# Earlier loading of two output-projection weight slabs, and a regrouped final RMS-norm tail over Activation, Vector, Pool and SP

A Trainium2 kernel in raw Bass, reviewed for correctness before it was run.

## The reference

~~~python
import math
import jax, jax.numpy as jnp
from jax import lax
import numpy as np
D_MODEL = 1024
BATCH = 1
SEQ = 1024
DEPTH = 1
CHUNK = 64
Q_BLOCK = 128
HEAD_DIM = 64
A_HEADS = 4
A_VDIM = 2 * HEAD_DIM
B_HEADS = 8
B_LEFT_CHUNKS = 8
B_BAND = (B_LEFT_CHUNKS + 1) * CHUNK
B_REL_CLIP = 128
C_HEADS = 8
T5_BUCKETS = 32
T5_MAX_DIST = 2048
N_BRANCH = 3
A_QK_W = A_HEADS * 2 * HEAD_DIM
A_V_W = A_HEADS * A_VDIM
B_W = B_HEADS * HEAD_DIM
C_W = C_HEADS * HEAD_DIM
IN_WIDTH = 2 * A_QK_W + A_V_W + 3 * B_W + 3 * C_W + C_HEADS + N_BRANCH * D_MODEL
D_FF = -(-8 * D_MODEL // (3 * 256)) * 256
RMS_EPS = 1e-6
NEG_INF = -1e30
kernel_name = "hybrid_gated_diff_band_forget_block"
def _split_points():
    widths = [A_QK_W, A_QK_W, A_V_W, B_W, B_W, B_W, C_W, C_W, C_W, C_HEADS, N_BRANCH * D_MODEL]
    pts, acc = [], 0
    for w in widths[:-1]:
        acc += w
        pts.append(acc)
    return pts
def _rmsnorm(x, g):
    xf = x.astype(jnp.float32)
    y = xf * lax.rsqrt(jnp.mean(xf * xf, axis=-1, keepdims=True) + RMS_EPS)
    return (y * g.astype(jnp.float32)).astype(x.dtype)
def _t5_bucket(rel):
    nb = T5_BUCKETS // 2
    max_exact = nb // 2
    n = jnp.abs(rel)
    nf = jnp.maximum(n, 1).astype(jnp.float32)
    large = max_exact + (jnp.log(nf / max_exact) / math.log(T5_MAX_DIST / max_exact) * (nb - max_exact)).astype(jnp.int32)
    large = jnp.minimum(large, nb - 1)
    return jnp.where(rel > 0, nb, 0) + jnp.where(n < max_exact, n, large)
def _diff_attention(q, k, v, t5_table, lam, lam_init, subln_g):
    b_, s_, h_ = q.shape[0], q.shape[1], q.shape[2]
    n_blk = s_ // Q_BLOCK
    scale = HEAD_DIM ** -0.5
    k_pos = jnp.arange(s_)
    k_chunk = k_pos // CHUNK
    qb = q.reshape(b_, n_blk, Q_BLOCK, h_, 2, HEAD_DIM).swapaxes(0, 1)
    def step(args):
        q_blk, i = args
        q_pos = i * Q_BLOCK + jnp.arange(Q_BLOCK)
        allowed = k_chunk[None, :] <= (q_pos // CHUNK)[:, None]
        bias = jnp.moveaxis(t5_table[_t5_bucket(k_pos[None, :] - q_pos[:, None])], -1, 0)
        s = jnp.einsum("bqhmd,bkhmd->bhmqk", q_blk, k).astype(jnp.float32) * scale
        s = jnp.where(allowed, s + bias.astype(jnp.float32)[None, :, None], NEG_INF)
        p = jax.nn.softmax(s, axis=-1)
        a = p[:, :, 0] - lam * p[:, :, 1]
        return jnp.einsum("bhqk,bkhe->bqhe", a.astype(v.dtype), v)
    o = lax.map(step, (qb, jnp.arange(n_blk)))
    o = o.swapaxes(0, 1).reshape(b_, s_, h_, A_VDIM)
    o = _rmsnorm(o, subln_g) * (1.0 - lam_init)
    return o.reshape(b_, s_, h_ * A_VDIM)
def _chunk_band_attention(q, k, v, rel_table):
    b_, s_, h_, d_ = q.shape
    n_chunk = s_ // CHUNK
    pad = B_LEFT_CHUNKS * CHUNK
    scale = d_ ** -0.5
    kp = jnp.pad(k, ((0, 0), (pad, 0), (0, 0), (0, 0)))
    vp = jnp.pad(v, ((0, 0), (pad, 0), (0, 0), (0, 0)))
    qi = jnp.arange(CHUNK)
    kj = jnp.arange(B_BAND)
    rel = jnp.clip((kj[None, :] - pad) - qi[:, None], -B_REL_CLIP, CHUNK - 1) + B_REL_CLIP
    bias = jnp.moveaxis(rel_table[rel], -1, 0).astype(jnp.float32)
    qc = q.reshape(b_, n_chunk, CHUNK, h_, d_).swapaxes(0, 1)
    def step(args):
        q_c, c = args
        start = c * CHUNK
        k_band = lax.dynamic_slice_in_dim(kp, start, B_BAND, axis=1)
        v_band = lax.dynamic_slice_in_dim(vp, start, B_BAND, axis=1)
        valid = (start - pad + kj) >= 0
        s = jnp.einsum("bqhd,bkhd->bhqk", q_c, k_band).astype(jnp.float32) * scale
        s = jnp.where(valid, s + bias, NEG_INF)
        p = jax.nn.softmax(s, axis=-1)
        return jnp.einsum("bhqk,bkhd->bqhd", p.astype(v.dtype), v_band)
    o = lax.map(step, (qc, jnp.arange(n_chunk)))
    return o.swapaxes(0, 1).reshape(b_, s_, h_ * d_)
def _forgetting_attention(q, k, v, log_f):
    b_, s_, h_, d_ = q.shape
    n_blk = s_ // Q_BLOCK
    scale = d_ ** -0.5
    c = jnp.cumsum(log_f, axis=1)
    c_k = c.transpose(0, 2, 1)
    k_pos = jnp.arange(s_)
    qb = q.reshape(b_, n_blk, Q_BLOCK, h_, d_).swapaxes(0, 1)
    cb = c.reshape(b_, n_blk, Q_BLOCK, h_).swapaxes(0, 1)
    def step(args):
        q_blk, c_blk, i = args
        q_pos = i * Q_BLOCK + jnp.arange(Q_BLOCK)
        causal = k_pos[None, :] <= q_pos[:, None]
        s = jnp.einsum("bqhd,bkhd->bhqk", q_blk, k).astype(jnp.float32) * scale
        s = s + c_blk.transpose(0, 2, 1)[..., None] - c_k[:, :, None, :]
        s = jnp.where(causal, s, NEG_INF)
        p = jax.nn.softmax(s, axis=-1)
        return jnp.einsum("bhqk,bkhd->bqhd", p.astype(v.dtype), v)
    o = lax.map(step, (qb, cb, jnp.arange(n_blk)))
    return o.swapaxes(0, 1).reshape(b_, s_, h_ * d_)
def setup_inputs(seed: int = 0) -> dict:
    key = jax.random.key(seed)
    ks = jax.random.split(key, 20)
    f32 = jnp.float32
    nrm = lambda k, shape, s: jax.random.normal(k, shape, f32) * s
    return {
        "x": nrm(ks[0], (BATCH, SEQ, D_MODEL), 1.0),
        "norm_mix_g": 1.0 + nrm(ks[1], (DEPTH, D_MODEL), 0.05),
        "w_in": nrm(ks[2], (DEPTH, D_MODEL, IN_WIDTH), D_MODEL ** -0.5),
        "b_forget": jax.random.uniform(ks[3], (DEPTH, C_HEADS), f32, 2.0, 6.0),
        "diff_lambda": nrm(ks[4], (DEPTH, 4, HEAD_DIM), 0.1),
        "diff_subln_g": 1.0 + nrm(ks[5], (DEPTH, A_VDIM), 0.05),
        "t5_table": nrm(ks[6], (T5_BUCKETS, A_HEADS), 0.5),
        "b_rel_table": nrm(ks[7], (DEPTH, B_REL_CLIP + CHUNK, B_HEADS), 0.5),
        "w_br_a": nrm(ks[8], (DEPTH, A_V_W, D_MODEL), A_V_W ** -0.5),
        "w_br_b": nrm(ks[9], (DEPTH, B_W, D_MODEL), B_W ** -0.5),
        "w_br_c": nrm(ks[10], (DEPTH, C_W, D_MODEL), C_W ** -0.5),
        "w_out": nrm(ks[11], (DEPTH, D_MODEL, D_MODEL), D_MODEL ** -0.5),
        "norm_ffn_g": 1.0 + nrm(ks[12], (DEPTH, D_MODEL), 0.05),
        "w_gate_up": nrm(ks[13], (DEPTH, D_MODEL, 2 * D_FF), D_MODEL ** -0.5),
        "w_down": nrm(ks[14], (DEPTH, D_FF, D_MODEL), D_FF ** -0.5),
        "final_norm_g": 1.0 + nrm(ks[15], (D_MODEL,), 0.05),
    }
def reference(x, norm_mix_g, w_in, b_forget, diff_lambda, diff_subln_g, t5_table, b_rel_table,
              w_br_a, w_br_b, w_br_c, w_out, norm_ffn_g, w_gate_up, w_down, final_norm_g):
    b_, s_, _ = x.shape
    splits = _split_points()
    for l in range(DEPTH):
        h = _rmsnorm(x, norm_mix_g[l])
        proj = h @ w_in[l]
        a_q, a_k, a_v, b_q, b_k, b_v, c_q, c_k, c_v, c_f, gates = jnp.split(proj, splits, axis=-1)
        lam_init = 0.8 - 0.6 * math.exp(-0.3 * l)
        lp = diff_lambda[l].astype(jnp.float32)
        lam = jnp.exp(jnp.sum(lp[0] * lp[1])) - jnp.exp(jnp.sum(lp[2] * lp[3])) + lam_init
        o_a = _diff_attention(a_q.reshape(b_, s_, A_HEADS, 2, HEAD_DIM),
                              a_k.reshape(b_, s_, A_HEADS, 2, HEAD_DIM),
                              a_v.reshape(b_, s_, A_HEADS, A_VDIM),
                              t5_table, lam, lam_init, diff_subln_g[l])
        o_b = _chunk_band_attention(b_q.reshape(b_, s_, B_HEADS, HEAD_DIM),
                                    b_k.reshape(b_, s_, B_HEADS, HEAD_DIM),
                                    b_v.reshape(b_, s_, B_HEADS, HEAD_DIM),
                                    b_rel_table[l])
        log_f = jax.nn.log_sigmoid((c_f + b_forget[l]).astype(jnp.float32))
        o_c = _forgetting_attention(c_q.reshape(b_, s_, C_HEADS, HEAD_DIM),
                                    c_k.reshape(b_, s_, C_HEADS, HEAD_DIM),
                                    c_v.reshape(b_, s_, C_HEADS, HEAD_DIM),
                                    log_f)
        g = jax.nn.sigmoid(gates.astype(jnp.float32)).astype(x.dtype).reshape(b_, s_, N_BRANCH, D_MODEL)
        merged = (g[:, :, 0] * (o_a @ w_br_a[l])
                  + g[:, :, 1] * (o_b @ w_br_b[l])
                  + g[:, :, 2] * (o_c @ w_br_c[l]))
        x = x + merged @ w_out[l]
        h = _rmsnorm(x, norm_ffn_g[l])
        gt, up = jnp.split(h @ w_gate_up[l], 2, axis=-1)
        x = x + (jax.nn.silu(gt) * up) @ w_down[l]
    return _rmsnorm(x, final_norm_g)
_drawn_inputs = setup_inputs
def setup_inputs(seed=0):
    import zlib
    import numpy as np
    out = dict(_drawn_inputs(seed))
    spreads = {}
    factors = {'diff_lambda': 50.801}
    for name, (base, spread) in spreads.items():
        noise = np.random.default_rng([zlib.crc32(name.encode()), seed]).standard_normal(out[name].shape)
        drawn = base * np.exp(spread * noise) if base else spread * noise
        out[name] = __import__('jax').numpy.asarray(drawn.astype(out[name].dtype))
    for name, factor in factors.items():
        out[name] = (out[name] * factor).astype(out[name].dtype)
    return out
~~~

## The kernel before

This version passed the check below.

Parts that the change does not touch are left out, as marked.

~~~python
import math
from contextlib import ExitStack
import numpy as np
import concourse.bass as bass
from concourse import mybir
F32 = mybir.dt.float32
F32R = mybir.dt.float32r
ALU = mybir.AluOpType
ACT = mybir.ActivationFunctionType
AX = mybir.AxisListType
P = 128
D = 1024
T = 1024
KT = D // P
TT = T // P
HALF = 512
CHUNK = 64
HD = 64
A_HEADS, B_HEADS, C_HEADS = 4, 8, 8
BR_W = 512
BR_COLS = 3 * BR_W
BR_K = BR_W // P
N_BRANCH = 3
FORGET_COL = N_BRANCH * BR_COLS
GATE_COL = FORGET_COL + C_HEADS
B_LEFT = 8
REL_CLIP = 128
REL_ROWS = REL_CLIP + CHUNK
T5_BUCKETS, T5_MAX = 32, 2048
D_FF = -(-8 * D // (3 * 256)) * 256
EPS = 1e-6
NEG = -1e30
LAM_INIT = 0.8 - 0.6 * math.exp(-0.3 * 0)
UNITS = 12
UPB = UNITS // N_BRANCH
STEPS = 16
GROUPS = 8
BAND_TILES = 5
A_SPAN = T
B_SPAN = BAND_TILES * P
A_VEC = A_SPAN + P - 1
B_VEC = B_SPAN + P - 1
EARLY_UNITS = 2
OUTS_EARLY = 4
LOW_K = 2
LOW_ROW = 32
# ... lines 47 to 64 left out
UNIT_CHUNKS = [chunks_through(b, STEPS - 1) for b in range(N_BRANCH)]
UNIT_OUTS = 8
assert all(c % 2 == 0 for c in UNIT_CHUNKS)
V_CHUNKS = 2
PIECE_K = 2
GROUP_PIECES = KT // PIECE_K
PIECES_BEFORE = 4
PIECES_BEFORE_V = 2
PIECES_AT = [
# ... lines 74 to 77 left out
EVAC_AT = [
# ... lines 79 to 82 left out
SPLIT_AT = [{0: 1, 2: 2, 10: 3}, {0: 1, 3: 2, 12: 3}, {0: 1, 4: 2, 8: 3}]
PROJ_BANKS = (3, 6, 1, 6, 6, 6)
LAST_PIECES_AT = [0, 1, 0, 1, 0, 1, 0, 1, 0, 1, 0, 1, 0, 1, 1, 0, 0]
LAST_EVAC_AT = {8: 0, 16: 1}
# ... lines 87 to 94 left out
def build(nc, x, norm_mix_g, w_in, b_forget, diff_lambda, diff_subln_g, t5_table, b_rel_table,
          w_br_a, w_br_b, w_br_c, w_out, norm_ffn_g, w_gate_up, w_down, final_norm_g,
          t5_onehot, rel_onehot, out):
    scratch = dict(
        vec_a=nc.dram_tensor("vec_a_scratch", (A_HEADS, A_VEC), F32, kind="Internal").ap(),
        vec_b=nc.dram_tensor("vec_b_scratch", (B_HEADS, B_VEC), F32, kind="Internal").ap(),
        bias_a=nc.dram_tensor("bias_a_scratch", (P, A_HEADS, A_VEC), F32, kind="Internal").ap(),
        bias_b=nc.dram_tensor("bias_b_scratch", (P, B_HEADS, B_VEC), F32, kind="Internal").ap(),
        neg_c=nc.dram_tensor("neg_c_scratch", (C_HEADS, T), F32, kind="Internal").ap(),
        heads_a=nc.dram_tensor("heads_a_scratch", (T, BR_W), F32, kind="Internal").ap(),
        heads_bc=nc.dram_tensor("heads_bc_scratch", (N_BRANCH - 1, UPB, P, T), F32, kind="Internal").ap(),
# ... lines 106 to 108 left out
    with ExitStack() as whole:
        sb = lambda name, shape, dt=F32: whole.enter_context(nc.sbuf_tensor(name, shape, dt))
# ... lines 111 to 121 left out
        keep["heads_stored"] = whole.enter_context(nc.semaphore("heads_stored"))
        ps = whole.enter_context(nc.psum_tensor("ps", [P, 8 * HALF], F32))
# ... lines 124 to 126 left out
        with ExitStack() as late:
            merged = late.enter_context(nc.sbuf_tensor("merged", [P, KT * T], F32))
            keep["act_hi"] = late.enter_context(nc.sbuf_tensor("act_hi", [P, BR_K, T], F32R))
            keep["act_lo"] = late.enter_context(nc.sbuf_tensor("act_lo", [P, BR_K, T], F32R))
# ... lines 131 to 138 left out
def block_norm(nc, ps, keep, scratch, x_tiles, norm_mix_g, w_in_k, b_forget, diff_lambda, diff_subln_g,
               t5_table, b_rel_table, norm_ffn_g, t5_onehot, rel_onehot):
    h_hi, h_lo = keep["h_hi"], keep["h_lo"]
    with ExitStack() as ctx:
        sb = lambda name, shape, dt=F32: ctx.enter_context(nc.sbuf_tensor(name, shape, dt))
        sem = lambda name: ctx.enter_context(nc.semaphore(name))
# ... lines 145 to 184 left out
        CUT_BANKS = (0, 1, 7, 2, 3)
        FORGET_BANK, C_BANK = 6, 4
# ... lines 187 to 482 left out
def block_attention(nc, ps, keep, scratch, w_in_k, w_br_b):
    h_hi, h_lo, ident = keep["h_hi"], keep["h_lo"], keep["ident_r"][:, :].bitcast(F32)
    with ExitStack() as ctx:
        sb = lambda name, shape, dt=F32: ctx.enter_context(nc.sbuf_tensor(name, shape, dt))
        sem = lambda name: ctx.enter_context(nc.semaphore(name))
# ... lines 488 to 493 left out
        with ExitStack() as first:
            sa = lambda name, shape, dt=F32: first.enter_context(nc.sbuf_tensor(name, shape, dt))
# ... lines 496 to 544 left out
        PART = [1, 0, 2]
        LAST_SLAB = 3 * UNITS - 1
        block = ctx.enter_context(nc.Block())
        @block.sync
        def _(sp):
# ... lines 550 to 586 left out
            for unit in range(UNITS):
# ... lines 588 to 597 left out
                elif unit + 2 == UNITS:
                    sp.wait_ge(w_split, LAST_SLAB)
                    sp.dma_start(w_raw[:, 0, :, :], w_in_k[:, :, GATE_COL + D:GATE_COL + D + P]).then_inc(w_loaded[0], 16)
                    sp.wait_ge(w_split, LAST_SLAB + 1)
                    sp.dma_start(w_raw[:, 1, 0:BR_K, :], w_br_b[0].rearrange("(k p) n -> p k n", p=P)[:, :, 0:P]).then_inc(w_loaded[1], 16)
                    sp.wait_ge(w_split, LAST_SLAB + 2)
                    sp.dma_start(w_raw[:, 0, :, :], w_in_k[:, :, GATE_COL + D + P:GATE_COL + D + 2 * P]).then_inc(w_loaded[0], 16)
            sp.wait_ge(heads_stored, 16 * UNITS)
            sp.dma_start(bias[:, 0, 0:EARLY_UNITS, :], scratch["heads_bc"][0, 0:EARLY_UNITS].rearrange("u p t -> p u t")).then_inc(heads_loaded, 16)
            store_heads(UNITS - 1)
            sp.wait_ge(heads_loaded, 16)
            sp.wait_ge(w_loaded[0], 8 * (LAST_SLAB + 1) + 32)
        @block.gpsimd
        def _(pool):
# ... lines 612 to 645 left out
        def _(act):
            def split_hi(w, slot, pair):
                act.wait_ge(w_loaded[slot], 16 * pair + 16)
                nc.scalar.activation(w_hi[:, slot, :, :], w_raw[:, slot, :, :], ACT.Copy).then_inc(w_hi_done, 1)
            def project_out(unit, g, par):
                cols, src = slice((g % 2) * HALF, (g % 2 + 1) * HALF), proj_bank(unit, g)
# ... lines 652 to 659 left out
                else:
                    nc.scalar.activation(q_st[0:HD, par, 0, cols], src[0:HD, :], ACT.Copy, scale=HD ** -0.5).then_inc(proj_hi, 1)
                    nc.scalar.activation(q_st[HD:P, par, 1, cols], src[HD:P, :], ACT.Copy, scale=HD ** -0.5).then_inc(proj_hi, 1)
            def v_hi(b, c, lc, par):
                act.wait_ge(turned, c["banks"] + (lc + 1))
# ... lines 665 to 681 left out
            def scale_probs(b, c, s):
                row = probs_of(b, s)[:, 0:tiles_of(b, place_of(b, s)[0])[1] * P]
                act.wait_ge(rinv_ready, UPB * UNIT_OUTS + STEPS * (c["unit"] - UPB) + (s + 1))
                nc.scalar.activation(row, row, ACT.Copy, scale=rinv[:, s % 4:s % 4 + 1]).then_inc(scaled[0], 1)
            def chunks_hi(b, c, s):
                done, tile = chunks_through(b, s - 1), 0
# ... lines 688 to 700 left out
            def o_low_a(c, i):
                act.wait_ge(pv_chunk, c["chunks"] + chunks_through(0, 2 * i + 1))
                act.wait_ge(rinv_ready, c["outs"] + (i + 1))
                nc.scalar.activation(o_low[:, i % 2 * P:(i % 2 + 1) * P], pv_bank[:, P:2 * P], ACT.Copy,
                                     scale=rinv[:, 2 * (i % 4):2 * (i % 4) + 1]).then_inc(o_low_ready, 1)
            def o_low_bc(c, g):
                m = g % 2
# ... lines 708 to 710 left out
            def unit_body(b, it, du, last=False):
# ... lines 712 to 720 left out
                for s in range(STEPS + 2):
# ... lines 722 to 725 left out
                    if last and s == 3:
                        act.wait_ge(w_loaded[1], 8 * LAST_SLAB + 24)
                        nc.scalar.activation(w_hi[:, 1, 0:BR_K, :], w_raw[:, 1, 0:BR_K, :], ACT.Copy).then_inc(w_hi_done, 1)
                    if not last and s in SPLIT_AT[b]:
                        j = SPLIT_AT[b][s]
# ... lines 731 to 762 left out
        def _(dve):
# ... lines 764 to 781 left out
            def v_low(b, c, lc, par):
# ... lines 783 to 786 left out
                else:
                    both = v_st[:, par, 4 * lc:4 * lc + 4, :].rearrange("p t (m x f) -> p t m x f", m=2, x=2)
                    hi, lo = (both[:, :, :, x, :] for x in range(2))
                    src = turn_bank[lc % 2].rearrange("p (t m f) -> p t m f", t=4, m=2)
                nc.vector.tensor_tensor(lo, src, hi.bitcast(F32), ALU.subtract).then_inc(turned_out, 1)
            def read_scores(b, c, s):
                i, m = place_of(b, s)
# ... lines 794 to 807 left out
                if b == 2:
                    h = 2 * c["local"] + m
                    c_q = keep["c_col"][:, i * C_HEADS + h:i * C_HEADS + h + 1]
                    dve.wait_ge(scores_read, c["step"] + (s + 1))
                    nc.vector.tensor_scalar(shift[:, col], neg_max[:, col], c_q, c_q, ALU.subtract, ALU.add).then_inc(shift_ready, 1)
            def chunks_low(b, c, s):
                done, tile = chunks_through(b, s - 1), 0
# ... lines 815 to 835 left out
            def mix_maps(c, i):
# ... lines 837 to 845 left out
                nc.vector.scalar_tensor_tensor(out=probs_a[:, q, 0:n], in0=probs_a[:, q + 1, 0:n], scalar=ratio[:, i % 2:i % 2 + 1],
                                               in1=probs_a[:, q, 0:n], op0=ALU.mult, op1=ALU.add).then_inc(mixed, 1)
            def heads_room(c):
                dve.wait_ge(heads_stored, 16 * (c["unit"] + 1))
            def o_out_a(c, i):
# ... lines 851 to 853 left out
                nc.vector.scalar_tensor_tensor(out=heads[:, i * P:(i + 1) * P], in0=pv_bank[:, 0:P],
                                               scalar=rinv[:, 2 * (i % 4):2 * (i % 4) + 1], in1=o_low[:, i % 2 * P:(i % 2 + 1) * P],
                                               op0=ALU.mult, op1=ALU.add).then_inc(o_out, 1)
            def o_out_bc(c, g):
                near = slice((g % 2) * HD, (g % 2 + 1) * HD)
# ... lines 859 to 861 left out
                nc.vector.tensor_tensor(heads[near, g // 2 * 2 * P:(g // 2 + 1) * 2 * P], pv_half(g)[near, :],
                                        o_low[near, :], ALU.add).then_inc(o_out, 1)
            def unit_body(b, it, du, project=True):
                c = counts(b, it, du) | {"par": du}
# ... lines 866 to 1043 left out
def block_merge(nc, ps, keep, scratch, merged, w_in_k, w_br, w_out):
    h_hi, h_lo, ident = keep["h_hi"], keep["h_lo"], keep["ident_r"][:, :].bitcast(F32)
    with ExitStack() as ctx:
        sb = lambda name, shape, dt=F32: ctx.enter_context(nc.sbuf_tensor(name, shape, dt))
        sem = lambda name: ctx.enter_context(nc.semaphore(name))
# ... lines 1049 to 1068 left out
        ORDER = (1, 2, 0)
        TURNS = TT
        LAST = N_BRANCH * KT - 1
# ... lines 1072 to 1088 left out
        def _(sp):
# ... lines 1090 to 1099 left out
            for b in range(N_BRANCH):
                br = w_br[ORDER[b]][0].rearrange("(k p) n -> p k n", p=P)
                def slabs(nt, q):
                    if isinstance(q, int) and q <= 1:
                        sp.sem_inc(g_loaded, 16)
                    else:
                        if not isinstance(q, int):
                            sp.wait_ge(g_split, 1)
                        sp.wait_ge(g_split, q)
                        sp.dma_start(g_raw, w_in_k[:, :, bass.ds(nt * P + (GATE_COL + ORDER[b] * D), P)]).then_inc(g_loaded, 16)
                    if isinstance(q, int) and q == 0:
                        sp.sem_inc(b_loaded, 16)
                    else:
                        if not isinstance(q, int):
                            sp.wait_ge(b_split, 1)
                        sp.wait_ge(b_split, q)
                        sp.dma_start(b_raw, br[:, :, bass.ds(nt * P, P)]).then_inc(b_loaded, 16)
                    if isinstance(q, int) and q == 1:
                        load_c_heads()
                    if isinstance(q, int) and q == KT:
                        load_a_heads()
                    if isinstance(q, int) and q == 2 * KT:
                        sp.wait_ge(staged, TURNS)
                        for n in range(2):
                            sp.dma_start(out_raw[n], out_w[n]).then_inc(out_loaded, 16)
                over_tiles(sp, b, slabs)
        @block.scalar
        def _(act):
            def gate_hi(q):
                act.wait_ge(g_loaded, 16 * q + 16)
                if not isinstance(q, int) or q:
                    act.wait_ge(gate_ready, 2 * q)
                nc.scalar.activation(g_hi, g_raw, ACT.Copy).then_inc(g_high, 1)
            def part_high(b, t):
                if b == 0 and t == 2 * EARLY_UNITS:
                    act.wait_ge(b_rest_loaded, 16)
                if b == 1 and isinstance(t, int) and t == 0:
                    act.wait_ge(c_loaded, 16 * UPB)
                nc.scalar.activation(flat(o_hi[b])[:, bass.ds(t * HALF, HALF)], o_flat[:, bass.ds(t * HALF, HALF)],
                                     ACT.Copy).then_inc(o_hi_done, 1)
            def o_high(b, t):
# ... lines 1141 to 1144 left out
                nc.scalar.activation(o_hi[b % 2][:, :, bass.ds(t * P, P)], turn_view(t), ACT.Copy,
                                     scale=keep["gain_sub"][:, :]).then_inc(o_hi_done, 1)
            def tile_body(b, nt, q):
                if isinstance(q, int) and q == 0:
# ... lines 1149 to 1157 left out
                if isinstance(q, int) and q == LAST:
                    act.wait_ge(summed, 2 * KT + 4)
                    act.wait_ge(out_loaded, 32)
                    for k in range(2):
                        nc.scalar.activation(keep["act_hi"][:, 2 + k, :], merged[:, k * T:(k + 1) * T], ACT.Copy).then_inc(m_high, 1)
# ... lines 1163 to 1175 left out
                if b == N_BRANCH - 2 and isinstance(nt, int):
                    act.wait_ge(a_loaded, 16)
                    for t in range(TT):
                        if t >= 2:
                            act.wait_ge(ssq_done, t - 1)
                        nc.scalar.activation(sq[:, t % 2, :], o_in[:, t, :], ACT.Square).then_inc(squared, 1)
                    act.wait_ge(mean_done, 1)
                    nc.scalar.activation(root[:, :], mean[:, :], ACT.Sqrt).then_inc(root_done, 1)
            act.sem_inc(g_high, 1)
            act.sem_inc(b_high, 1)
# ... lines 1186 to 1188 left out
        def _(dve):
            chained = [0]
            def link(ins):
                chained[0] += 1
                ins.then_inc(chain, 1)
                dve.wait_ge(chain, chained[0])
            def gate_low(q):
                dve.wait_ge(g_high, q + 1)
                nc.vector.tensor_tensor(g_lo, g_raw, g_hi.bitcast(F32), ALU.subtract).then_inc(g_split, 1)
            def o_low(b, t):
                dve.wait_ge(o_hi_done, t + (TURNS * b + 1))
# ... lines 1200 to 1208 left out
            def norm_heads():
                for t in range(TT):
                    dve.wait_ge(squared, t + 1)
                    nc.vector.tensor_reduce(ssq[:, t * A_HEADS:(t + 1) * A_HEADS], sq[:, t % 2, :].rearrange("p (h f) -> p h f", f=P),
                                            AX.X, ALU.add).then_inc(ssq_done, 1)
                dve.wait_ge(ssq_done, TT)
                nc.vector.tensor_scalar(mean[:, :], ssq[:, :], 1.0 / P, EPS, ALU.mult, ALU.add).then_inc(mean_done, 1)
                dve.wait_ge(mean_done, 1)
                dve.wait_ge(root_done, 1)
                newton_rstd(nc, link, rstd[:, :], mean[:, :], root[:, :], inv[:, :], tmp[:, :])
# ... lines 1219 to 1225 left out
            def tile_body(b, nt, q):
# ... lines 1227 to 1232 left out
                if not isinstance(q, int) or q:
                    dve.wait_ge(b_high, q + 1)
                    nc.vector.tensor_tensor(b_lo, b_raw, b_hi.bitcast(F32), ALU.subtract).then_inc(b_split, 1)
                if b == N_BRANCH - 1 and isinstance(nt, int) and nt == 0:
                    o_low(b, TURNS - 1)
# ... lines 1238 to 1243 left out
                for half in range(2):
# ... lines 1245 to 1249 left out
                    if b:
                        dve.wait_ge(gated, 2 * q + (half + 1))
                        nc.vector.tensor_tensor(dst, dst, prod[:, half, :], ALU.add).then_inc(summed, 1)
                if b == N_BRANCH - 2 and isinstance(nt, int):
                    norm_heads()
# ... lines 1255 to 1269 left out
        def _(pe):
# ... lines 1271 to 1276 left out
            def gate(q, halves=(0, 1)):
                pe.wait_ge(g_split, q + 1)
                for half in halves:
                    cols = slice(half * HALF, (half + 1) * HALF)
# ... lines 1281 to 1284 left out
            def tile_body(b, nt, q):
# ... lines 1286 to 1298 left out
                if isinstance(nt, int) and nt == 0:
                    pe.wait_ge(o_lo_done, TURNS * (b + 1))
                pe.wait_ge(b_split, q + 1)
                for half in range(2):
                    cols = slice(half * HALF, (half + 1) * HALF)
# ... lines 1304 to 1323 left out
def block_ffn(nc, ps, keep, merged, x_tiles, w_out, w_gate_up, w_down, final_norm_g, out):
    h_hi, h_lo, ident = keep["h_hi"], keep["h_lo"], keep["ident_r"][:, :].bitcast(F32)
    FT = D_FF // P
    PAIRS = FT // 2
    OUT_GROUPS = KT // 2
    OUTS = TT * 2
    with ExitStack() as ctx:
        sb = lambda name, shape, dt=F32: ctx.enter_context(nc.sbuf_tensor(name, shape, dt))
        sem = lambda name: ctx.enter_context(nc.semaphore(name))
# ... lines 1333 to 1342 left out
        res_loaded = [sem(f"res_loaded{t}") for t in range(TT)]
        gain_loaded = sem("gain_loaded")
        w_loaded = [sem("wf_loaded0"), sem("wf_loaded1")]
        w_hi_done, w_split = sem("wf_hi_done"), sem("wf_split4")
        m_hi, m_lo = sem("merged_hi"), sem("merged_lo")
        down_ready, added = sem("down_ready"), sem("res_added")
        squared, mean_done, root_done, scaled, turned, h2_hi, h2_lo = (sem("res_" + n) for n in
            ("squared", "mean_done", "root_done", "scaled", "turned", "h_hi", "h_lo"))
        chain = sem("res_chain")
        gate_ready, up_ready, silu_done, hid_done, hid_hi, hid_lo = (sem(n) for n in
            ("ffn_gate_ready", "ffn_up_ready", "silu_done", "hid_done", "hid_hi", "hid_lo"))
        final_done, out_stored = sem("final_done"), sem("out_stored")
        gained, half_gained, rstd_done, act_final, mean_begun = (sem(n) for n in
            ("gained", "half_gained", "last_rstd", "act_final", "mean_begun"))
        LAST_ON_ACT = 4
        gate_w = w_gate_up[0].rearrange("(k p) n -> p k n", p=P)
        out_w = w_out[0].rearrange("(k p) n -> k p n", p=P)
        down_w = w_down[0].rearrange("(k p) n -> p k n", p=P)
        out_tiles = out[0].rearrange("(t p) d -> p t d", p=P)
        G0, U0, G1, U1, D0, D1, D0_LAST, D1_LAST = range(8)
        w_hi = {kind: gu_hi[:, kind % 2, :] for kind in (G0, U0, G1, U1, D0_LAST, D1_LAST)} | {D0: down_hi[:, 0, :], D1: down_hi[:, 1, :]}
        w_lo = {kind: gu_lo[:, kind % 2, :] for kind in (G0, U0, G1, U1, D0_LAST, D1_LAST)} | {D0: down_lo[:, 0, :], D1: down_lo[:, 1, :]}
        FIRST = [(G0, 0), (U0, 0), (G1, 0), (U1, 0), (G0, 1)]
        SLABS_OUT = 2 * OUT_GROUPS
        BASE = SLABS_OUT + len(FIRST)
        assert BASE % 2 == 1
        def turn_bank(g):
# ... lines 1370 to 1376 left out
        FIRST_SLABS = [(kind, i, SLABS_OUT + n, (SLABS_OUT + n) % 2, (SLABS_OUT + n) // 2) for n, (kind, i) in enumerate(FIRST)]
        END = BASE + 6 * (PAIRS - 1) - 1
        LAST_SLABS = [(kind, PAIRS - 1, END + n, (END + n) % 2, (END + n) // 2) for n, kind in enumerate((D0_LAST, D1_LAST))]
# ... lines 1380 to 1387 left out
        def _(sp):
            def load(kind, i, number, slot):
                if not isinstance(number, int):
                    sp.wait_ge(w_split, 1)
                if not isinstance(number, int) or number >= 2:
                    sp.wait_ge(w_split, number - 1)
                if kind in (D0, D1, D0_LAST, D1_LAST):
                    src = down_w[:, bass.ds(2 * i + (kind - D0) % 2, 1), :].rearrange("p k n -> p (k n)")
                    dst = w_raw[:, slot, :]
                else:
                    col = (0 if kind in (G0, G1) else D_FF) + (P if kind in (G1, U1) else 0)
                    src = gate_w[:, :, bass.ds(2 * P * i + col, P)]
                    dst = w_raw[:, slot, :].rearrange("p (k n) -> p k n", k=KT)
                sp.dma_start(dst, src).then_inc(w_loaded[slot], 16)
            for number in range(SLABS_OUT):
                if number < 2:
                    sp.sem_inc(w_loaded[number], 16)
                else:
                    sp.wait_ge(w_split, number - 1)
                    sp.dma_start(w_raw[:, number % 2, :], out_w[number]).then_inc(w_loaded[number % 2], 16)
                if number < 4:
                    for t in (2 * number, 2 * number + 1):
                        sp.dma_start(res[:, t, :], x_tiles[:, t, :]).then_inc(res_loaded[t], 16)
                if number == 4:
                    sp.dma_start(gain, final_norm_g.rearrange("(o d) -> o d", o=1).to_broadcast([P, D])).then_inc(gain_loaded, 16)
            for kind, i, number, slot, _ in FIRST_SLABS:
                load(kind, i, number, slot)
            def pair_body(i, par, last):
                for kind, j, number, slot, _ in pair_slabs(i, last):
                    load(kind, j, number, slot)
            over_pairs(sp, pair_body)
            for kind, i, number, slot, _ in LAST_SLABS:
                load(kind, i, number, slot)
            for t in range(TT - 1):
                if t < LAST_ON_ACT:
                    sp.wait_ge(act_final, t + 1)
                else:
                    sp.wait_ge(final_done, t - LAST_ON_ACT + 1)
                sp.dma_start(out_tiles[:, t, :], res[:, t, :]).then_inc(out_stored, 16)
            sp.wait_ge(final_done, TT - LAST_ON_ACT)
            sp.dma_start(out_tiles[:, TT - 1, HALF:D], res[:, TT - 1, HALF:D]).then_inc(out_stored, 16)
            sp.wait_ge(out_stored, 16 * (TT + 1))
        @block.gpsimd
        def _(pool):
            pool.wait_ge(gain_loaded, 16)
            for t in range(LAST_ON_ACT):
                pool.wait_ge(squared, TT + t + 1)
                nc.gpsimd.tensor_tensor(res[:, t, :], res[:, t, :], gain, ALU.mult).then_inc(gained, 1)
        def slot_free(eng, kind, i):
            if kind in (D0, D1):
                eng.wait_ge(down_ready, OUTS * i + OUTS * OUT_GROUPS)
            elif kind in (D0_LAST, D1_LAST):
                eng.wait_ge(gate_ready if kind == D0_LAST else up_ready, 4 * PAIRS)
            elif kind in (G0, U0):
                if not isinstance(i, int) or i:
                    eng.wait_ge(gate_ready if kind == G0 else up_ready, 4 * i)
            else:
                eng.wait_ge(gate_ready if kind == G1 else up_ready, 4 * i + 2)
        @block.scalar
        def _(act):
            def split_hi(slab):
                kind, i, number, raw, loads = slab
                act.wait_ge(w_loaded[raw], 16 * loads + 16)
                slot_free(act, kind, i)
                nc.scalar.activation(w_hi[kind], w_raw[:, raw, :], ACT.Copy).then_inc(w_hi_done, 1)
            def silu_part(i, j):
                for half in range(2):
# ... lines 1455 to 1463 left out
            def square(t, col):
                if t >= 2:
                    act.wait_ge(squared, col - 1)
                nc.scalar.activation(junk[:, t % 2, :], res[:, t, :], ACT.Square, accum_out=ssq[:, col:col + 1]).then_inc(squared, 1)
            act.sem_inc(w_hi_done, 2)
            act.sem_inc(m_hi, 2)
            for n in range(2, 2 * OUT_GROUPS):
                act.wait_ge(w_loaded[n % 2], 16 * (n // 2 + 1))
                if n >= 4:
                    act.wait_ge(down_ready, OUTS * (n // 2 - 1))
                nc.scalar.activation(out_slab(n)[0], w_raw[:, n % 2, :], ACT.Copy).then_inc(w_hi_done, 1)
                nc.scalar.activation(h_hi[:, n, :], merged[:, n * T:(n + 1) * T], ACT.Copy).then_inc(m_hi, 1)
            split_hi(FIRST_SLABS[0])
            split_hi(FIRST_SLABS[1])
            def take_squares(tiles, norm):
                for t in tiles:
                    act.wait_ge(added, OUTS * (OUT_GROUPS - 1 if norm == 0 else OUT_GROUPS + PAIRS - 1) + 2 * t + 2)
                    if t == 0 and norm == 0:
                        act.wait_ge(m_lo, 2 * OUT_GROUPS)
                    square(t, norm * TT + t)
            def take_root(half, norm):
                c = slice(norm * TT + 4 * half, norm * TT + 4 * half + 4)
                act.wait_ge(mean_done, 2 * norm + half + 1)
                nc.scalar.activation(root[:, c], mean[:, c], ACT.Sqrt).then_inc(root_done, 1)
            def take_last_root(number, lo, hi):
                act.wait_ge(mean_done, number + 1)
                nc.scalar.activation(root[:, lo:hi], mean[:, lo:hi], ACT.Sqrt).then_inc(root_done, 1)
            def h_high(half):
                for k in range(KT):
                    g = half * KT + k
                    act.wait_ge(turned, g + 1)
                    nc.scalar.activation(h_hi[:, k, half * HALF:(half + 1) * HALF], turn_bank(g), ACT.Copy,
                                         scale=keep["gain_ffn"][:, k:k + 1]).then_inc(h2_hi, 1)
            take_squares(range(0, 4), 0)
            take_root(0, 0)
# ... lines 1499 to 1524 left out
            for slab in LAST_SLABS:
                split_hi(slab)
            def final(t, number):
                act.wait_ge(gained, t + 1)
                act.wait_ge(rstd_done, number)
                nc.scalar.activation(res[:, t, :], res[:, t, :], ACT.Copy, scale=rstd[:, TT + t:TT + t + 1]).then_inc(act_final, 1)
            def square_half(half):
                col, cols = 2 * TT - 1 + half, slice(half * HALF, (half + 1) * HALF)
                act.wait_ge(added, OUTS * (OUT_GROUPS + PAIRS - 1) + OUTS - 1 + half)
                act.wait_ge(squared, col - 1)
                nc.scalar.activation(junk[:, 1, cols], res[:, TT - 1, cols], ACT.Square, accum_out=ssq[:, col:col + 1]).then_inc(squared, 1)
            take_squares(range(0, 4), 1)
            take_root(0, 1)
            final(0, 1)
            for n, t in enumerate(range(4, 7)):
                take_squares([t], 1)
                take_last_root(3 + n, TT + t, TT + t + 1)
                final(n + 1, 1)
            square_half(0)
            square_half(1)
            take_last_root(6, 2 * TT - 1, 2 * TT)
            act.wait_ge(half_gained, 1)
            act.wait_ge(rstd_done, 2)
            nc.scalar.activation(res[:, TT - 1, 0:HALF], normed[:, 0, 0:HALF], ACT.Copy,
                                 scale=rstd[:, 2 * TT - 1:2 * TT]).then_inc(act_final, 1)
            act.wait_ge(act_final, LAST_ON_ACT + 1)
            act.dma_start(out_tiles[:, TT - 1, 0:HALF], res[:, TT - 1, 0:HALF]).then_inc(out_stored, 16)
        @block.vector
        def _(dve):
            chained = [0]
            def link(ins):
                chained[0] += 1
                ins.then_inc(chain, 1)
                dve.wait_ge(chain, chained[0])
            def split_lo(slab):
                kind, i, number, raw, _ = slab
                dve.wait_ge(w_hi_done, number + 1)
                nc.vector.tensor_tensor(w_lo[kind], w_raw[:, raw, :], w_hi[kind].bitcast(F32),
                                        ALU.subtract).then_inc(w_split, 1)
            def add_group(group, outputs=range(OUTS)):
                for o in outputs:
                    t, c = divmod(o, 2)
                    cols = slice(c * HALF, (c + 1) * HALF)
                    src = first_bank(ps, o) if isinstance(group, int) and group == 0 else bank(ps, 4 + o % 4)
                    dve.wait_ge(down_ready, OUTS * group + (o + 1))
                    nc.vector.tensor_tensor(res[:, t, cols], res[:, t, cols], src, ALU.add).then_inc(added, 1)
            def hid_part(i, par, j):
                for half in range(2):
# ... lines 1573 to 1578 left out
                for half in range(2):
# ... lines 1580 to 1582 left out
                    nc.vector.tensor_tensor(act_lo[:, 2 * par + j, cols], hid[:, half, :], act_hi[:, 2 * par + j, cols].bitcast(F32),
                                            ALU.subtract).then_inc(hid_lo, 1)
            def stats(half, norm):
                c = slice(norm * TT + 4 * half, norm * TT + 4 * half + 4)
                dve.wait_ge(squared, norm * TT + 4 * half + 4)
                nc.vector.tensor_scalar(mean[:, c], ssq[:, c], 1.0 / D, EPS, ALU.mult, ALU.add).then_inc(mean_done, 1)
                dve.wait_ge(mean_done, 2 * norm + half + 1)
                dve.wait_ge(root_done, 2 * norm + half + 1)
                newton_rstd(nc, link, rstd[:, c], mean[:, c], root[:, c], inv[:, c], tmp[:, c])
            def h_low(half, ks):
                for k in ks:
# ... lines 1594 to 1596 left out
                    nc.vector.scalar_tensor_tensor(out=h_lo[part], in0=turn_bank(g), scalar=keep["gain_ffn"][:, k:k + 1],
                                                   in1=h_hi[part].bitcast(F32), op0=ALU.mult, op1=ALU.subtract).then_inc(h2_lo, 1)
            def scale(half, tiles):
                for t in tiles:
                    if half:
# ... lines 1602 to 1606 left out
            def split_out(n):
                dve.wait_ge(w_hi_done, n + 1)
                hi, lo = out_slab(n)
                nc.vector.tensor_tensor(lo, w_raw[:, n % 2, :], hi.bitcast(F32), ALU.subtract).then_inc(w_split, 1)
            def split_merged(n):
                dve.wait_ge(m_hi, n + 1)
# ... lines 1613 to 1656 left out
                    split_lo(slabs[5])
                hid_part(i, par, 1)
            over_pairs(dve, pair_body)
            group = OUT_GROUPS + PAIRS - 2
            add_group(group, range(0, 4))
            split_lo(LAST_SLABS[0])
            add_group(group, range(4, 6))
            split_lo(LAST_SLABS[1])
            add_group(group, range(6, OUTS))
            def finish(t, cols=slice(0, D)):
                nc.vector.scalar_tensor_tensor(out=res[:, t, cols], in0=res[:, t, cols], scalar=rstd[:, TT + t:TT + t + 1],
                                               in1=gain[:, cols], op0=ALU.mult, op1=ALU.mult).then_inc(final_done, 1)
            def last_stats(number, t):
                c = slice(TT + t, TT + t + 1)
                if t < TT - 1:
                    dve.wait_ge(squared, TT + t + 1)
                    nc.vector.tensor_scalar(mean[:, c], ssq[:, c], 1.0 / D, EPS, ALU.mult, ALU.add).then_inc(mean_done, 1)
                else:
                    dve.wait_ge(squared, 2 * TT + 1)
                    nc.vector.scalar_tensor_tensor(out=mean[:, c], in0=ssq[:, 2 * TT:2 * TT + 1], scalar=1.0 / D, in1=first_mean[:, :],
                                                   op0=ALU.mult, op1=ALU.add).then_inc(mean_done, 1)
                dve.wait_ge(mean_done, number + 1)
                dve.wait_ge(root_done, number + 1)
                newton_rstd(nc, link, rstd[:, c], mean[:, c], root[:, c], inv[:, c], tmp[:, c])
            group = OUT_GROUPS + PAIRS - 1
            add_group(group, range(0, 8))
            dve.wait_ge(gain_loaded, 16)
            add_group(group, [8])
            stats(0, 1)
            dve.sem_inc(rstd_done, 1)
            for n, t in enumerate(range(4, 7)):
                add_group(group, [9 + 2 * n, 10 + 2 * n])
                last_stats(3 + n, t)
                if t < 6:
                    finish(t)
            dve.wait_ge(squared, 2 * TT)
            nc.vector.tensor_scalar(first_mean[:, :], ssq[:, 2 * TT - 1:2 * TT], 1.0 / D, EPS, ALU.mult, ALU.add).then_inc(mean_begun, 1)
            dve.wait_ge(added, OUTS * group + OUTS - 1)
            nc.vector.tensor_tensor(normed[:, 0, 0:HALF], res[:, TT - 1, 0:HALF], gain[:, 0:HALF], ALU.mult).then_inc(half_gained, 1)
            add_group(group, [15])
            finish(6)
            dve.wait_ge(mean_begun, 1)
            last_stats(6, TT - 1)
            dve.sem_inc(rstd_done, 1)
            finish(TT - 1, slice(HALF, D))
        @block.tensor
        def _(pe):
            def down(group, a, w, outputs=range(OUTS)):
                for o in outputs:
                    t, c = divmod(o, 2)
                    rows, cols = slice(t * P, (t + 1) * P), slice(c * HALF, (c + 1) * HALF)
                    if not isinstance(group, int) or group or o >= 4:
                        pe.wait_ge(added, OUTS * group + (o - 3))
                    for kk in range(2):
                        last = three_passes(nc, bank(ps, 4 + o % 4), a[kk][0][:, rows], a[kk][1][:, rows],
                                            w[kk][0][:, cols], w[kk][1][:, cols], kk == 0, kk == 1)
# ... lines 1713 to 1738 left out
            for kp in range(OUT_GROUPS):
# ... lines 1740 to 1742 left out
                if kp == 0:
                    pe.sem_inc(down_ready, OUTS_EARLY)
                    for o in range(OUTS_EARLY, OUTS):
                        if o >= 8:
                            pe.wait_ge(added, o - 7 if o < 12 else o - 3)
                        first_outputs(nc, ps, keep, o).then_inc(down_ready, 1)
                    continue
# ... lines 1750 to 1796 left out
_INS = ["x", "norm_mix_g", "w_in", "b_forget", "diff_lambda", "diff_subln_g", "t5_table", "b_rel_table",
        "w_br_a", "w_br_b", "w_br_c", "w_out", "norm_ffn_g", "w_gate_up", "w_down", "final_norm_g"]
def kernel(**inputs):
# ... lines 1800 to 1804 left out
    for name, value in data.items():
        a = np.ascontiguousarray(value)
        arrays[f"in_{name}"] = a
        args.append(nc.dram_tensor(f"in_{name}", a.shape, mybir.dt.from_np(a.dtype), kind="ExternalInput").ap())
    args.append(nc.dram_tensor("out", (1, T, D), F32, kind="ExternalOutput").ap())
# ... lines 1810 to 1813 left out
~~~

## The change

The merge block now fetches `w_out` slabs 2 and 3 into the shared raw-weight buffer as soon as its own last gate and branch slabs have been split, so the FFN block starts with four slabs already on chip. In the final norm, row tiles 0 to 4 and 6 are multiplied by the gain on Pool and scaled on Activation, while Vector finishes tiles 5 and 7. The statistics are taken in three groups (tiles 0–3, 4–5, 6–7), which shortens the chain of Newton steps and stores after the last down-projection output.

~~~diff
--- before.py
+++ after.py
@@ -1122,8 +1122,12 @@
                         sp.wait_ge(staged, TURNS)
                         for n in range(2):
                             sp.dma_start(out_raw[n], out_w[n]).then_inc(out_loaded, 16)
                 over_tiles(sp, b, slabs)
+            for n, used in ((2, g_split), (3, b_split)):
+                sp.wait_ge(used, LAST + 1)
+                sp.dma_start(keep["w_raw"][:, n % 2, :, :].rearrange("p k n -> p (k n)"), out_w[n]).then_inc(out_loaded, 16)
+            sp.wait_ge(out_loaded, 64)
         @block.scalar
         def _(act):
             def gate_hi(q):
                 act.wait_ge(g_loaded, 16 * q + 16)
@@ -1351,11 +1355,10 @@
         chain = sem("res_chain")
         gate_ready, up_ready, silu_done, hid_done, hid_hi, hid_lo = (sem(n) for n in
             ("ffn_gate_ready", "ffn_up_ready", "silu_done", "hid_done", "hid_hi", "hid_lo"))
         final_done, out_stored = sem("final_done"), sem("out_stored")
-        gained, half_gained, rstd_done, act_final, mean_begun = (sem(n) for n in
-            ("gained", "half_gained", "last_rstd", "act_final", "mean_begun"))
-        LAST_ON_ACT = 4
+        gained, rstd_done, act_final, mean_begun = (sem(n) for n in ("gained", "last_rstd", "act_final", "mean_begun"))
+        LAST_ON_ACT = 5
         gate_w = w_gate_up[0].rearrange("(k p) n -> p k n", p=P)
         out_w = w_out[0].rearrange("(k p) n -> k p n", p=P)
         down_w = w_down[0].rearrange("(k p) n -> p k n", p=P)
         out_tiles = out[0].rearrange("(t p) d -> p t d", p=P)
@@ -1399,10 +1402,10 @@
                     src = gate_w[:, :, bass.ds(2 * P * i + col, P)]
                     dst = w_raw[:, slot, :].rearrange("p (k n) -> p k n", k=KT)
                 sp.dma_start(dst, src).then_inc(w_loaded[slot], 16)
             for number in range(SLABS_OUT):
-                if number < 2:
-                    sp.sem_inc(w_loaded[number], 16)
+                if number < 4:
+                    sp.sem_inc(w_loaded[number % 2], 16)
                 else:
                     sp.wait_ge(w_split, number - 1)
                     sp.dma_start(w_raw[:, number % 2, :], out_w[number]).then_inc(w_loaded[number % 2], 16)
                 if number < 4:
@@ -1417,21 +1420,22 @@
                     load(kind, j, number, slot)
             over_pairs(sp, pair_body)
             for kind, i, number, slot, _ in LAST_SLABS:
                 load(kind, i, number, slot)
-            for t in range(TT - 1):
-                if t < LAST_ON_ACT:
-                    sp.wait_ge(act_final, t + 1)
-                else:
-                    sp.wait_ge(final_done, t - LAST_ON_ACT + 1)
+            for t in range(LAST_ON_ACT):
+                sp.wait_ge(act_final, t + 1)
                 sp.dma_start(out_tiles[:, t, :], res[:, t, :]).then_inc(out_stored, 16)
-            sp.wait_ge(final_done, TT - LAST_ON_ACT)
-            sp.dma_start(out_tiles[:, TT - 1, HALF:D], res[:, TT - 1, HALF:D]).then_inc(out_stored, 16)
+            sp.wait_ge(final_done, 1)
+            sp.dma_start(out_tiles[:, LAST_ON_ACT, :], res[:, LAST_ON_ACT, :]).then_inc(out_stored, 16)
+            for half in range(2):
+                cols = slice(half * HALF, (half + 1) * HALF)
+                sp.wait_ge(final_done, 2 + half)
+                sp.dma_start(out_tiles[:, TT - 1, cols], res[:, TT - 1, cols]).then_inc(out_stored, 16)
             sp.wait_ge(out_stored, 16 * (TT + 1))
         @block.gpsimd
         def _(pool):
             pool.wait_ge(gain_loaded, 16)
-            for t in range(LAST_ON_ACT):
+            for t in (0, 1, 2, 3, 4, 6):
                 pool.wait_ge(squared, TT + t + 1)
                 nc.gpsimd.tensor_tensor(res[:, t, :], res[:, t, :], gain, ALU.mult).then_inc(gained, 1)
         def slot_free(eng, kind, i):
             if kind in (D0, D1):
@@ -1533,23 +1537,26 @@
                 act.wait_ge(added, OUTS * (OUT_GROUPS + PAIRS - 1) + OUTS - 1 + half)
                 act.wait_ge(squared, col - 1)
                 nc.scalar.activation(junk[:, 1, cols], res[:, TT - 1, cols], ACT.Square, accum_out=ssq[:, col:col + 1]).then_inc(squared, 1)
             take_squares(range(0, 4), 1)
+            take_squares([4], 1)
             take_root(0, 1)
             final(0, 1)
-            for n, t in enumerate(range(4, 7)):
-                take_squares([t], 1)
-                take_last_root(3 + n, TT + t, TT + t + 1)
-                final(n + 1, 1)
+            take_squares([5], 1)
+            final(1, 1)
+            take_last_root(3, TT + 4, TT + 6)
+            final(2, 1)
+            take_squares([6], 1)
+            final(3, 1)
             square_half(0)
+            final(4, 2)
             square_half(1)
-            take_last_root(6, 2 * TT - 1, 2 * TT)
-            act.wait_ge(half_gained, 1)
-            act.wait_ge(rstd_done, 2)
-            nc.scalar.activation(res[:, TT - 1, 0:HALF], normed[:, 0, 0:HALF], ACT.Copy,
-                                 scale=rstd[:, 2 * TT - 1:2 * TT]).then_inc(act_final, 1)
+            take_last_root(4, TT + 6, 2 * TT)
+            act.wait_ge(gained, LAST_ON_ACT + 1)
+            act.wait_ge(rstd_done, 3)
+            nc.scalar.activation(res[:, TT - 2, :], res[:, TT - 2, :], ACT.Copy, scale=rstd[:, 2 * TT - 2:2 * TT - 1]).then_inc(act_final, 1)
             act.wait_ge(act_final, LAST_ON_ACT + 1)
-            act.dma_start(out_tiles[:, TT - 1, 0:HALF], res[:, TT - 1, 0:HALF]).then_inc(out_stored, 16)
+            act.dma_start(out_tiles[:, TT - 2, :], res[:, TT - 2, :]).then_inc(out_stored, 16)
         @block.vector
         def _(dve):
             chained = [0]
             def link(ins):
@@ -1665,40 +1672,37 @@
             add_group(group, range(6, OUTS))
             def finish(t, cols=slice(0, D)):
                 nc.vector.scalar_tensor_tensor(out=res[:, t, cols], in0=res[:, t, cols], scalar=rstd[:, TT + t:TT + t + 1],
                                                in1=gain[:, cols], op0=ALU.mult, op1=ALU.mult).then_inc(final_done, 1)
-            def last_stats(number, t):
-                c = slice(TT + t, TT + t + 1)
-                if t < TT - 1:
-                    dve.wait_ge(squared, TT + t + 1)
-                    nc.vector.tensor_scalar(mean[:, c], ssq[:, c], 1.0 / D, EPS, ALU.mult, ALU.add).then_inc(mean_done, 1)
-                else:
-                    dve.wait_ge(squared, 2 * TT + 1)
-                    nc.vector.scalar_tensor_tensor(out=mean[:, c], in0=ssq[:, 2 * TT:2 * TT + 1], scalar=1.0 / D, in1=first_mean[:, :],
-                                                   op0=ALU.mult, op1=ALU.add).then_inc(mean_done, 1)
+            def begin_stats(lo, hi):
+                dve.wait_ge(squared, hi)
+                nc.vector.tensor_scalar(mean[:, lo:hi], ssq[:, lo:hi], 1.0 / D, EPS, ALU.mult, ALU.add).then_inc(mean_done, 1)
+            def end_stats(number, lo, hi):
                 dve.wait_ge(mean_done, number + 1)
                 dve.wait_ge(root_done, number + 1)
-                newton_rstd(nc, link, rstd[:, c], mean[:, c], root[:, c], inv[:, c], tmp[:, c])
+                newton_rstd(nc, link, rstd[:, lo:hi], mean[:, lo:hi], root[:, lo:hi], inv[:, lo:hi], tmp[:, lo:hi])
+                dve.sem_inc(rstd_done, 1)
             group = OUT_GROUPS + PAIRS - 1
-            add_group(group, range(0, 8))
+            add_group(group, range(0, 10))
+            begin_stats(TT, TT + 4)
+            add_group(group, [10])
+            end_stats(2, TT, TT + 4)
+            add_group(group, [11, 12])
+            begin_stats(TT + 4, TT + 6)
+            add_group(group, [13])
+            end_stats(3, TT + 4, TT + 6)
             dve.wait_ge(gain_loaded, 16)
-            add_group(group, [8])
-            stats(0, 1)
-            dve.sem_inc(rstd_done, 1)
-            for n, t in enumerate(range(4, 7)):
-                add_group(group, [9 + 2 * n, 10 + 2 * n])
-                last_stats(3 + n, t)
-                if t < 6:
-                    finish(t)
+            add_group(group, [14, 15])
+            finish(5)
             dve.wait_ge(squared, 2 * TT)
             nc.vector.tensor_scalar(first_mean[:, :], ssq[:, 2 * TT - 1:2 * TT], 1.0 / D, EPS, ALU.mult, ALU.add).then_inc(mean_begun, 1)
-            dve.wait_ge(added, OUTS * group + OUTS - 1)
-            nc.vector.tensor_tensor(normed[:, 0, 0:HALF], res[:, TT - 1, 0:HALF], gain[:, 0:HALF], ALU.mult).then_inc(half_gained, 1)
-            add_group(group, [15])
-            finish(6)
-            dve.wait_ge(mean_begun, 1)
-            last_stats(6, TT - 1)
-            dve.sem_inc(rstd_done, 1)
+            nc.vector.tensor_scalar(mean[:, 2 * TT - 2:2 * TT - 1], ssq[:, 2 * TT - 2:2 * TT - 1], 1.0 / D, EPS, ALU.mult, ALU.add).then_inc(mean_begun, 1)
+            dve.wait_ge(squared, 2 * TT + 1)
+            dve.wait_ge(mean_begun, 2)
+            nc.vector.scalar_tensor_tensor(out=mean[:, 2 * TT - 1:2 * TT], in0=ssq[:, 2 * TT:2 * TT + 1], scalar=1.0 / D, in1=first_mean[:, :],
+                                           op0=ALU.mult, op1=ALU.add).then_inc(mean_done, 1)
+            end_stats(4, TT + 6, 2 * TT)
+            finish(TT - 1, slice(0, HALF))
             finish(TT - 1, slice(HALF, D))
         @block.tensor
         def _(pe):
             def down(group, a, w, outputs=range(OUTS)):
~~~

## The check

The check is the build for the chip, then a run in the instruction-level simulator with its race detector on. The run must end, and the outputs must be finite and agree with the reference within bounds. The ways it can end:

A. it passes
B. a data race: two accesses to the same memory (SBUF, PSUM or DRAM) that nothing orders, a PSUM bank conflict among them
C. a semaphore race: a wait that different increments can meet, or an increment or clear that is not ordered with a wait and can change what the wait sees
D. deadlock or hang: instructions wait on each other for ever, whether the build finds the cycle, the simulator stops, or the run times out
E. NaN or inf turns up in an output or on the way
F. wrong values: finite, but they differ from the reference by more than the check allows
G. a read of memory that was never written or still holds another tile's data, or an access out of bounds
H. the build refuses the kernel: no space, an operand or instruction that the hardware rules do not allow, or a check of the builder such as low-precision accumulation
I. the chip stops the program with an error

## The review, before the run

**Final norm, counts.** `mean_done` is 2 after the first norm, then 3, 4 and 5 from the two `begin_stats` calls and the last `scalar_tensor_tensor`. `end_stats(2/3/4)` waits for 3, 4 and 5. `root_done` follows the same numbers through `take_root(0, 1)`, `take_last_root(3, …)` and `take_last_root(4, …)`.

`rstd_done` reaches 1, 2 and 3. The waits are 1 for `final(0..3, 1)`, 2 for `final(4, 2)` and 3 for tile 6.

Pool raises `gained` six times, in the order 0, 1, 2, 3, 4, 6. `final(t)` needs t+1 and tile 6 needs `LAST_ON_ACT + 1` = 6, so these agree. `act_final` ends at 6 and `final_done` at 3. `out_stored` counts 5 + 1 + 2 stores on SP and one on Activation: 9 × 16 = `16 * (TT + 1)`.

**Final norm, order.** Vector has added eleven outputs before `end_stats(2)`, and `take_squares([4], 1)` needs ten before `take_root`. It has added 13 before `begin_stats(TT + 4, TT + 6)`, and square 5 needs 12. Square 6 needs 14, which `add_group(group, [13])` supplies before `end_stats(3)`. No cycle appears.

`finish(5)` and both halves of tile 7 follow squares that themselves waited on `added`, so the read-after-write and write-after-read orders hold. Pool's writes wait on `squared` in the same way. `mean[:, 14]` and `first_mean` are covered by `dve.wait_ge(mean_begun, 2)` before `mean_done` rises. The arithmetic is unchanged. Closed.

**FFN slab counts.** With `number < 4`, SP raises `w_loaded[0]` and `w_loaded[1]` to 32 each. Activation's loop starts at n = 2 and waits for 32, then 48 at n = 4. Slab 4's load waits for `w_split` ≥ 3, which comes after slab 2's split. Closed.

**Raw buffer in the merge block.** Slab 2 overwrites the gate raw half after `g_split` ≥ 24. `gate_low(23)` raises that count after waiting on `g_high`, so both readers are done. Slab 3 does the same through `b_split`. PE waits for the same values, so 24 is reached. `sp.wait_ge(out_loaded, 64)` lands the data before the block ends. No data race on `w_raw`. That the FFN's `w_raw` is a view of `keep["w_raw"]` lies in lines not shown, but the attention block's prefetch into it for later use makes this likely.

**The semaphore `out_loaded`.** This deserves the least trust. SP already raises it by 16 from each of two DMAs into `out_raw[n]`, issued at q = 16. Activation, at q = `LAST`, runs `act.wait_ge(out_loaded, 32)`. Before the change, 32 was the total, so 32 could only mean that both slabs had landed.

Now two further DMAs raise the same semaphore. They are released by `g_split` and `b_split` reaching 24, not by Activation having passed its wait.

`gate_hi(q)` waits for `gate_ready` ≥ 2q, that is, for the previous tile's gate matmuls. The gate is evidently prepared one tile ahead, since attention preloads gate slab 1. `gate_hi(23)` therefore most likely precedes the `LAST` wait in Activation's program, and nothing visible makes `gate_low(23)` depend on that wait.

SP may then issue slab 2 while the wait on 32 is still open. Slab 0 (16) plus slab 2 (16), or partial counts from three DMAs, meet 32 while slab 1 is still in flight. Sharing SP's queue does not help: the Trainium skill's page on DMA says that completion is not FIFO per issuing engine and that in-flight transfers sharing a semaphore can satisfy each other's waits.

In practice several tiles of work separate the loads, so the values would probably be right. A detector that works from ordering should still object. Elsewhere the kernel avoids this pattern, with one `res_loaded[t]` per tile, two `w_loaded` slots, and the separate `a_loaded`, `b_rest_loaded` and `c_loaded`. A separate semaphore for slabs 2 and 3 would remove the doubt.

The one way out is a hidden placement of `gate_hi(LAST)` after the `out_loaded` wait, which seems unlikely.

Chances: A 0.27, B 0.05, C 0.60, D 0.02, E 0.01, F 0.02, G 0.01, H 0.02, I 0.00.

Forecast: C.

## The result

The version passed the check. It also gave the right result on a Trainium2 chip.

## Which parts matter

Each of these was run through the same check:

- the change without its part at lines 1126 to 1126 (from `@block.scalar`) of the kernel before: gave wrong values ("output 0 (1, 1024, 1024): relative error 3.480e-01 (under 2e-2 is asked for); farthest at (0, 643, 282): 0.4172396659851074 for -1.7343640327453613")
- the change without its part at lines 1421 to 1428 (from `for t in range(TT - 1):`) of the kernel before: failed with a data race ("RaceCondition: Single-core race (core 0) / READ(residual) without proper synchronization with prior op WRITE(residual) which is Activation instruction #1158, but this READ is only synchronized with Activation instructions through #1157. The current op is SDMA packets on HWDGE queue of SP (qSPDynamicHW) engines 0,1,2,3,4,5,6,7,8,9,10,11,12,13,14,15 (#251 on engine 0). / Prior Instruction I-10620 : ACT Activation wait:S[last_rstd]>=3 out=[dt.float32@residual_set+6144:[[8192, 128], [1, 1024]]] in=[dt.float32@residual_set+6144:[[8192, 128], [1, 1024]], 0, dt")

## Why

**Slabs 2 and 3.** `block_ffn` now credits `sp.sem_inc(w_loaded[number % 2], 16)` for four slabs. Slabs 2 and 3 are read from `w_raw` with no load of their own in that block.

The merge block must therefore have put them there. The run without that part gave relative error 3.480e-01. Activation then split whatever the buffer still held, as if it were `w_out`. This also shows that the credits cannot stand alone, and the passing version shows that `keep["w_raw"]` feeds the FFN block's `w_raw`.

**Overwriting the buffer.** `sp.wait_ge(used, LAST + 1)` is 24 on `g_split` or `b_split`. `gate_low(23)` raises `g_split` to 24 after waiting for `g_high`, so Activation and Vector have both read the gate slab. `b_split` works likewise. `sp.wait_ge(out_loaded, 64)` is the total of four loads, so all have landed before the block ends.

**The shared `out_loaded`.** Activation's wait for 32 could be spoiled only if slab 2 or 3 incremented while slab 0 or 1 was in flight. SP issues slab 3 after slab 2. A chain rules this out:

- SP issues slabs 0 and 1 at q = 16. It issues gate slabs 17 to 23 after them on the same queue.
- `gate_hi(23)` waits for `g_loaded` ≥ 384, the full count including gate slab 23. Only then can `g_split` reach 24 and slab 2 be issued.
- These loads span 128 partitions, so each uses all 16 SDMA engines. The Trainium skill's DMA page says that an increment lands only after every earlier write of that engine.

So `out_loaded` is already 32 when slab 2 is issued, even if Activation has not reached its wait. A release by an earlier event, with no full-width load waited for in between, could let slab 2 fill in for slab 1 (not run).

**Stores.** Tile 6 is now finished by Activation, and `act.wait_ge(act_final, LAST_ON_ACT + 1)`, which is 6, orders its store. SP waits on `final_done` only for tiles 5 and 7.

With the old SP loop left in, SP stores tile 6 after `final_done` ≥ 2, a count now met by the first half of tile 7. The detector reported this: the unordered write is at `residual_set+6144`, which is 6 × 1024, and it carries `wait:S[last_rstd]>=3`.

**Statistics.** `mean_done` reaches 3, 4 and 5, `root_done` follows, and `rstd_done` reaches 1, 2 and 3 against the same waits. `mean[:, 14]` and `first_mean` are both complete at `dve.wait_ge(mean_begun, 2)`, before the last `mean_done`. Waiting for 1 there would cover `first_mean` alone at that wait; whether the later `mean_done` would still order `mean[:, 14]` before the square root was not run.

**Not settled.** No run isolates the `out_loaded` wait. The place of `gate_hi(LAST)` relative to it is among the lines left out. Whether the detector follows the chain above, a hidden program order, or queue order is not shown.

## On a chip

This version also gave the right result on a Trainium2 chip. What a simulator pass leaves open is the real landing order of the loads that share `out_loaded`. That order rests on the skill's DMA page (strongly ordered increments, 16 engines for 128 partitions), and one right result agrees with it without proving it for every timing.

## The review in hindsight

The counts and orders in the final norm were right, as was the ordering of the raw buffer. The forecast of C was wrong, and it turned on this sentence: "Slab 0 (16) plus slab 2 (16), or partial counts from three DMAs, meet 32 while slab 1 is still in flight."

It assumed, without checking, that slab 1 could still be in flight when slab 2 is issued. The review showed only that Activation's wait might still be open. An open `wait_ge` is not spoiled by a later increment if the increments that it counts must all have landed before the later one can be issued.

Visible lines, with the DMA page's rule on increments, answer this for the chip. `act.wait_ge(g_loaded, 16 * q + 16)` for q = 23 stands before the `g_split` value that releases slab 2. SP issues gate slabs 17 to 23 after slabs 0 and 1.

The rule cited, that completion is not FIFO per issuing engine, is correct. The same skill page warns of a later one-engine DMA that says nothing about an earlier 16-engine one. Here the later load is full-width and waited to its full count.

The review came close with "several tiles of work separate the loads", but treated that as a matter of timing when it is an ordering. Its one way out, a hidden placement of `gate_hi(LAST)`, is not needed for that order; whether the detector relied on it is not shown.

## What to carry to other kernels

When a change adds DMAs to a semaphore that already has a wait at a partial total, ask whether the earlier increments have all landed before the new DMA can be issued. Check which later DMA is waited for to its full count before that issue, whether it follows the earlier ones on the same queue, and how many engines each uses: a later load on fewer engines says nothing about the others. The DMA page's own advice is one semaphore per in-flight slot. When work moves from one engine to another, recount every store that waited on the old engine's semaphore: the run with the old store loop failed with a race for this reason. When a block credits loads as done in advance, find the earlier block that makes them, since the run without it gave wrong values.
